# A change to a kernel

A Trainium2 kernel in raw Bass. Each change is traced through the code before it is run; then its result is given, and at the end why.

## The inputs

From the reference program:

~~~python
D_MODEL = 2048
BATCH = 1
SEQ = 512
DEPTH = 1
D_HEAD = 64
N_ATTN_HEADS = D_MODEL // 256
D_VALUE = 2 * D_HEAD
ATTN_WIDTH = N_ATTN_HEADS * D_VALUE
CONV_WIDTH = D_MODEL // 2
CONV_SIZE = 3
Q_BLOCK = 128
ROPE_THETA = 10000.0
NORM_EPS = 1e-5
DEEPNORM_ALPHA = (2.0 * DEPTH) ** 0.25
DEEPNORM_BETA = (8.0 * DEPTH) ** -0.25
SEG_WIDTHS = (ATTN_WIDTH, ATTN_WIDTH, ATTN_WIDTH, ATTN_WIDTH,
              CONV_WIDTH, CONV_WIDTH, CONV_WIDTH, CONV_WIDTH,
              D_MODEL, D_MODEL)
IN_WIDTH = sum(SEG_WIDTHS)
SEG_SPLITS = tuple(int(v) for v in np.cumsum(SEG_WIDTHS)[:-1])
kernel_name = "hybrid_diffattn_shortconv_gated_deepnorm"
_drawn_inputs = setup_inputs
def setup_inputs(seed: int = 0) -> dict:
    key = jax.random.key(seed)
    ks = jax.random.split(key, 20)
    f32 = jnp.float32
    L, D = DEPTH, D_MODEL
    nrm = lambda k, shape: jax.random.normal(k, shape, f32)
    x = nrm(ks[0], (BATCH, SEQ, D))
    c = nrm(ks[1], (BATCH, D))
    positions = jnp.broadcast_to(jnp.arange(SEQ, dtype=jnp.int32), (BATCH, SEQ))
    w_mod = nrm(ks[2], (L, D, 3 * D)) * (0.2 * D ** -0.5)
    b_mod = nrm(ks[3], (L, 3 * D)) * 0.02
    col_scale = jnp.concatenate([
        jnp.full((w,), DEEPNORM_BETA if i in (2, 6) else 1.0, f32)
        for i, w in enumerate(SEG_WIDTHS)])
    w_in = nrm(ks[4], (L, D, IN_WIDTH)) * (D ** -0.5) * col_scale
    lq1 = nrm(ks[5], (L, D_HEAD)) * 0.1
    lk1 = nrm(ks[6], (L, D_HEAD)) * 0.1
    lq2 = nrm(ks[7], (L, D_HEAD)) * 0.1
    lk2 = nrm(ks[8], (L, D_HEAD)) * 0.1
    subln_gain = 1.0 + 0.02 * nrm(ks[9], (L, D_VALUE))
    conv_w = nrm(ks[10], (L, CONV_SIZE, CONV_WIDTH)) * (CONV_SIZE ** -0.5)
    w_proj_a = nrm(ks[11], (L, ATTN_WIDTH, D)) * (DEEPNORM_BETA * ATTN_WIDTH ** -0.5)
    w_proj_b = nrm(ks[12], (L, CONV_WIDTH, D)) * (DEEPNORM_BETA * CONV_WIDTH ** -0.5)
    w_out = nrm(ks[13], (L, D, D)) * (DEEPNORM_BETA * D ** -0.5)
    ln_gain = 1.0 + 0.02 * nrm(ks[14], (L, D))
    ln_bias = 0.02 * nrm(ks[15], (L, D))
    return {"x": x, "c": c, "positions": positions, "w_mod": w_mod, "b_mod": b_mod,
            "w_in": w_in, "lambda_q1": lq1, "lambda_k1": lk1, "lambda_q2": lq2,
            "lambda_k2": lk2, "subln_gain": subln_gain, "conv_w": conv_w,
            "w_proj_a": w_proj_a, "w_proj_b": w_proj_b, "w_out": w_out,
            "ln_gain": ln_gain, "ln_bias": ln_bias}
def setup_inputs(seed=0):
    import zlib
    import numpy as np
    out = dict(_drawn_inputs(seed))
    spreads = {}
    factors = {'b_mod': 8.0,
     'lambda_q1': 200.0,
     'lambda_k1': 8.0,
     'lambda_q2': 8.0,
     'lambda_k2': 8.0,
     'subln_gain': 111.29,
     'conv_w': 4.026,
     'w_proj_a': 3.367,
     'w_proj_b': 4.109,
     'ln_gain': 21.425,
     'ln_bias': 21.331}
    for name, (base, spread) in spreads.items():
        noise = np.random.default_rng([zlib.crc32(name.encode()), seed]).standard_normal(out[name].shape)
        drawn = base * np.exp(spread * noise) if base else spread * noise
        out[name] = __import__('jax').numpy.asarray(drawn.astype(out[name].dtype))
    for name, factor in factors.items():
        out[name] = (out[name] * factor).astype(out[name].dtype)
    return out
~~~

## The kernel

This version passes the check below. Parts that the changes do not touch are left out, as marked.

~~~python
from contextlib import ExitStack
import itertools
import numpy as np
import concourse.bass as bass
from concourse import mybir
F32 = mybir.dt.float32
F32R = mybir.dt.float32r
I32 = mybir.dt.int32
ALU = mybir.AluOpType
ACT = mybir.ActivationFunctionType
AX = mybir.AxisListType
P = 128
D = 2048
T = 512
KT = D // P
HEADS = 8
DH = 64
SEG = 1024
NT = T // P
COLS = 512
GATE_A, GATE_B = 8 * SEG, 8 * SEG + D
EPS = 1e-5
ALPHA = 2.0 ** 0.25
LAMBDA_INIT = 0.8 - 0.6
BIG = 3.0e38
RAW_START = 4
BASE = 1
GROUPS = 8
G_COLS = 2 * P
MOD_CHUNKS = 4
MOD_STEPS = 4
SCALE_SLOTS = 8
# ... lines 33 to 46 stand in the diff
HEAD0 = HQ + 8
FIRST_BLOCKS = 4
G_TILES = 3
# ... lines 50 to 55 left out
FULL, SHORT = 2, 2
LATE_TILES = FULL * 4
S0, S_BLOCK0 = B0 + FULL * MERGE_HALVES, B_BLOCK0 + FULL * MERGE_BLOCKS
# ... lines 59 to 65 stand in the diff
TURNED_AT = {3: (0, 0), 2: (1, 0), 0: (1, 384), 1: (2, 0)}
PROB_AT = {3: 0, 2: 512, 0: 896, 1: 1024}
PACKED = 1280
# ... lines 69 to 78 left out
def decoder_block(nc, x, xT, cT, positions, w_mod, b_mod, b_cols, w_in, lams, gain, conv_w, w_tail,
                  ln_gain, ln_bias, consts, out):
    ctx = ExitStack()
    with ctx:
        def sb(name, shape, dt=F32, scope=None):
            return (scope or ctx).enter_context(nc.sbuf_tensor(name, shape, dt))
        def sem(name):
            return ctx.enter_context(nc.semaphore(name))
# ... lines 87 to 96 left out
        neg_lam = sb("neg_lam", [P, 1])
        row_max = sb("row_max", [P, 8])
        neg_max = sb("neg_max", [P, 8])
        row_sum = sb("row_sum", [P, 8])
# ... lines 101 to 120 stand in the diff
            place.close()
# ... lines 122 to 128 stand in the diff
                                        ("lam_in", [P, 4, DH], F32)])
        (bias_acc, bias_w, ya, gate_in, q_raw, q_rot, k_raw, k_rot, g_b, v_hi, z_a, e_a, prob0, prob1,
         prob_t, o_f, prod, mix) = stage([
            ("bias_acc", [P, SPILLED * P], F32), ("bias_w", [P, COLS], F32), ("ya", [P, HEADS, T], F32), ("gate_in", [P, D // 2], F32),
# ... lines 133 to 139 left out
        _, q_hi, q_lo, k_hi, k_lo, v_lo, _, pt_lo, pt_hi = stage([
# ... lines 141 to 145 left out
        _, sq_hi, sq_lo = stage([("before_sq", [P, (4 + HEADS) * T + D // 2 + 8 * T + 2 * PACKED], F32),
                                 ("sq_hi", [P, T], F32R), ("sq_lo", [P, T], F32R)])
        cb_f, cc_f = prob1[:, 0:T], prob1[:, T:2 * T]
# ... lines 149 to 157 stand in the diff
        g_raw = nc.dram_tensor("g_raw", (SPILLED * P, T), F32, kind="Internal").ap().rearrange(
            "(n p) t -> p n t", p=P)
        g_late = nc.dram_tensor("g_late", (HEADS * P, T), F32, kind="Internal").ap().rearrange(
            "(n p) t -> p n t", p=P)
        def scale_in(c):
            at = (c % SCALE_SLOTS) * MOD_STEPS * G_COLS
            return w_mod_in[:, at:at + MOD_STEPS * G_COLS].rearrange("p (k c) -> p k c", k=MOD_STEPS)
        def shift_in(d):
            at = (d % SHIFT_SLOTS) * MOD_STEPS * COLS
            return w_mod_in[:, at:at + MOD_STEPS * COLS].rearrange("p (k c) -> p k c", k=MOD_STEPS)
# ... lines 168 to 173 stand in the diff
        small_in = sem("small_in")
        ones_set = sem("ones_set")
# ... lines 176 to 207 left out
        raw_landed = [sem("raw_landed0"), sem("raw_landed1")]
        hi_ready = sem("hi_ready")
        lo_ready = sem("lo_ready")
        half_done = sem("half_done")
        bank_full = [sem(f"bank_full{n}") for n in range(3)]
        bank_drained = [sem(f"bank_drained{n}") for n in range(4)]
# ... lines 214 to 239 left out
        ya_done = sem("ya_done")
# ... lines 241 to 249 stand in the diff
        y_ready = sem("y_ready")
# ... lines 251 to 254 left out
        def _(pool):
            def store(n, first, tiles, source):
                pool.dma_start(g_raw[:, first:first + tiles, :], source).then_inc(g_stored[n], 16)
# ... lines 258 to 301 left out
            pool.wait_ge(late_stored, 16 * HEADS)
# ... lines 303 to 308 stand in the diff
                sp.wait_ge(lo_ready, i * (2 * per) + (2 * (u - 1) + RAW_START))
            def head_unit(s, col, raw_slot):
                rows = w_in[s * 4 * P:(s + 1) * 4 * P, :]
                for n, group in enumerate((0, SEG, GATE_B + LATE_TILES * P, 3 * SEG)):
                    sp.dma_start(raw[:, raw_slot, :, n * P:(n + 1) * P],
                                 rows[:, bass.ds(col + group, P)].rearrange("(k p) c -> p k c", p=P)
                                 ).then_inc(raw_landed[raw_slot], 16)
# ... lines 316 to 323 left out
            def first_tile(k):
                sp.dma_start(x_in[:, k, :], xT[k * P:(k + 1) * P, :]).then_inc(x_landed[0] if k else first_x, 16)
                row = w_in[k * P:(k + 1) * P, GATE_A:GATE_A + (4 + G_TILES) * P]
# ... lines 327 to 347 left out
            def plain_unit(w, r, col, i, per, unit):
                wait_raw(i, per, unit)
                sp.dma_start(raw[:, unit % 2], w[r * 4 * P:(r + 1) * 4 * P, bass.ds(col, COLS)].rearrange(
                    "(k p) c -> p k c", p=P)).then_inc(raw_landed[unit % 2], 64)
# ... lines 352 to 437 left out
            with sp.Fori(0, FULL) as i:
                for s in range(4):
                    plain_unit(w_in, s, i * COLS + GATE_B, i, 6, B0 // 2 + s)
                for s in (4, 5):
                    plain_unit(w_tail, s + 2, i * COLS, i, 6, B0 // 2 + s)
# ... lines 443 to 452 stand in the diff
            sp.wait_ge(stored, 16 * Y_COUNT[-1])
        @block.scalar
        def _(act):
            def copy(dst, src):
                return act.activation(dst, src, ACT.Copy)
# ... lines 458 to 463 left out
            def round_at(first, i, per, s):
                act.wait_ge(half_done, i * per + (first + s - LEAD + BASE))
                round_raw(first + s, i, per)
# ... lines 467 to 652 left out
            for s in range(MERGE_HALVES):
                round_at(A0, 0, 0, s + LEAD)
                if s == 7:
                    for n in range(4):
# ... lines 657 to 661 left out
                        act.activation(h[:, SPILLED + n, :], acc[:, n, :], ACT.Sigmoid
                                       ).then_inc(bank_drained[n], 1)
            for e in range(ENDS):
                for s in range(4):
                    round_at(A_END0, 0, 0, 4 * e + s + LEAD)
                    if s == 0:
                        act.wait_ge(bias_ready, 1)
                        act.wait_ge(g_back[e], 16)
# ... lines 670 to 678 stand in the diff
                    if s == 7:
                        act.wait_ge(y_split, 2 * HEADS)
                        for n in range(4):
                            act.wait_ge(h_ready, i * 4 + BASE)
                            if n < 3:
                                act.wait_ge(bank_full[n], i * 2 + (B_BLOCK0 + 1))
                            else:
                                act.wait_ge(half_done, i * MERGE_HALVES + (B0 + 8 + BASE))
                            act.activation(sig_b[:, n, :], acc[:, n, :], ACT.Sigmoid
# ... lines 688 to 725 stand in the diff
            def own(ins):
                ins.then_inc(step, 1)
                count[1] += 1
            def settle(i=0, per=0):
                dve.wait_ge(step, i * per + (count[0] + count[1]))
            def close(per, times=1):
                assert per == count[1], (per, count)
                count[0] += per * times
                count[1] = 0
            def lo_half(first, i, per, s):
                dve.wait_ge(hi_ready, i * per + (first + s + 1))
                f = first + s
                width = G_TILES * P if f < 2 * GROUPS and f % 2 else COLS
                ins = dve.tensor_tensor(w_lo[:, f % SLOTS, :, 0:width],
                                        raw[:, (f // 2) % 2, 2 * (f % 2):2 * (f % 2) + 2, 0:width],
                                        w_hi[:, f % SLOTS, :, 0:width].bitcast(F32), ALU.subtract)
                ins.then_inc(lo_ready, 1)
# ... lines 743 to 750 left out
            def sum_chunk(q, n, rows, width, sums):
                for a in range(MOD_STEPS):
                    e = MOD_STEPS * (MOD_CHUNKS * q + n) + a
                    dst = mod_sum[:, q % 2, a % sums, 0:width]
                    scale = c_col[:, MOD_STEPS * n + a:MOD_STEPS * n + a + 1]
# ... lines 756 to 1124 left out
            for n in range(4):
                dve.wait_ge(gate_reduced, 1)
                own(dve.tensor_scalar(gate[:, n * 512:(n + 1) * 512], misc[:, :] if n == 3 else sc[:, n, :],
                                      float(P), None, ALU.mult))
            dve.wait_ge(half_done, B0 + BASE)
# ... lines 1130 to 1139 stand in the diff
                for n in range(4):
                    if n < 3:
                        dve.wait_ge(bank_full[n], i * 2 + (B_BLOCK0 + 2))
                    else:
                        dve.wait_ge(half_done, i * MERGE_HALVES + (B0 + MERGE_HALVES + BASE))
                    dve.wait_ge(bank_drained[n], i * 2 + (B_BLOCK0 + 1 + BASE))
                    dve.tensor_tensor(sig_b[:, n, :], acc[:, n, :], sig_b[:, n, :], ALU.mult
                                      ).then_inc(bank_drained[n], 1)
                for n in range(4):
                    dve.wait_ge(bank_drained[n], i * 2 + (B_BLOCK0 + 2 + BASE))
                    tile = h[:, bass.ds(i * 4 + n, 1), :].rearrange("p a t -> p (a t)")
# ... lines 1151 to 1162 stand in the diff
                    else:
                        dve.wait_ge(half_done, S0 + 4 * (e + 1) + BASE)
                    dve.wait_ge(sig_ready, SPILLED + 4 * e + n + 1)
                    dve.tensor_tensor(sig_b[:, n, :], acc[:, n, :], sig_b[:, n, :], ALU.mult
                                      ).then_inc(bank_drained[n], 1)
                for n in range(4):
# ... lines 1169 to 1218 stand in the diff
                    dve.scalar_tensor_tensor(res[:, t, c0:c1], res[:, t, c0:c1], rstd[:, t:t + 1],
                                             ln_b[:, c0:c1], ALU.mult, ALU.add).then_inc(y_ready, 1)
        @block.tensor
        def _(pe):
            def three(dst, a_hi, a_lo, b_hi, b_lo, first, last):
                pe.matmul(dst, a_hi, b_hi, start=first, stop=False)
                pe.matmul(dst, a_hi, b_lo, start=False, stop=False)
                return pe.matmul(dst, a_lo, b_hi, start=False, stop=last)
            def half(first, i, per, s, block0, blocks, at, n_halves, m_hi, m_lo, tokens=False):
                pe.wait_ge(lo_ready, i * per + (first + s + 1 + RAW_START))
                slot = (first + s) % SLOTS
                for n in range(4):
                    if at == 0:
                        pe.wait_ge(bank_drained[n], i * blocks + block0 + BASE)
                    for kk in range(2):
                        k = 2 * at + kk
                        cols = slice(n * P, (n + 1) * P)
                        ends = at == 0 and kk == 0, at == n_halves - 1 and kk == 1
                        if tokens:
                            ins = three(acc[:, n, :], m_hi[:, k, cols], m_lo[:, k, cols],
                                        w_hi[:, slot, kk, :], w_lo[:, slot, kk, :], *ends)
                        else:
                            ins = three(acc[:, n, :], w_hi[:, slot, kk, cols], w_lo[:, slot, kk, cols],
                                        m_hi[:, k, :], m_lo[:, k, :], *ends)
                    if n == 3:
                        ins.then_inc(half_done, 1)
                    elif at == n_halves - 1:
                        ins.then_inc(bank_full[n], 1)
            def gate_half(g):
                f = 2 * g + 1
                pe.wait_ge(lo_ready, f + 1 + RAW_START)
                for n in range(G_TILES):
                    cols = slice(n * P, (n + 1) * P)
# ... lines 1252 to 1327 left out
            def attend(i, s):
# ... lines 1329 to 1352 left out
                if s == 6:
                    pe.wait_ge(v_split, i + 1)
                    pe.wait_ge(pt_ready, i + 1 + BASE)
                    for j in range(NT - 1):
                        at = slice(PROB_AT[3 - j], PROB_AT[3 - j] + T - j * P)
# ... lines 1358 to 1392 left out
            for n in range(4):
                dst = misc[:, :] if n == 3 else sc[:, n, :]
# ... lines 1395 to 1397 left out
            with pe.Fori(0, FULL) as i:
# ... lines 1399 to 1401 left out
                for s in range(8, 12):
                    half(B0, i, MERGE_HALVES, s, B_BLOCK0 + 1, 2, s - 8, 4, y_hi, y_lo)
# ... lines 1404 to 1432 stand in the diff
    from concourse.bass_utils import run_bass_kernel_spmd
# ... lines 1434 to 1452 left out
    ins, sent = {}, {}
# ... lines 1454 to 1456 left out
        ins[name] = nc.dram_tensor(f"in_{name}", v.shape, mybir.dt.from_np(v.dtype), kind="ExternalInput").ap()
# ... lines 1458 to 1461 left out
~~~

## The check

Each version is built for the chip and then run in the instruction-level simulator with its race detector on. The run must end, and the outputs must be finite and agree with the reference within bounds. A version can fail by a data race, a semaphore race, a deadlock, NaN or inf, wrong values, a read of memory that it has not written, or a refusal by the build. The simulator fills memory that was never written with NaN and refuses most reads of bytes that still belong to an earlier tile.

## Change 1, to the kernel above

~~~diff
--- before.py
+++ after.py
@@ -33,14 +33,12 @@
 SHIFT_SLOTS = 4
 SHIFTS = D // COLS
 SCALE_STEPS = GROUPS * MOD_CHUNKS * MOD_STEPS
-Y_PARTS = (((0, 1024), (1024, 2048)),) * (NT - 1) + (((0, 1024), (1024, 1664), (1664, 2048)),)
+Y_PARTS = (((0, 1024), (1024, 2048)), ((0, 1024), (1024, 1664), (1664, 2048)))
 Y_COUNT = tuple(itertools.accumulate(len(parts) for parts in Y_PARTS))
-SHARED = 2
 LEAD = 3
 SLOTS = 4
 HC_HALVES, HC_BLOCKS = 16, 2
 MERGE_HALVES, MERGE_BLOCKS = 12, 2
-OUT_HALVES, OUT_BLOCKS = 8, 1
 G2 = GROUPS * 2 + 2
 V0 = G2 + 8
 HQ = V0 + 16
@@ -59,7 +57,18 @@
 BIAS_PIECES = 6
 SHIFT_BEFORE = (G2 + 1, G2 + 4, G2 + 7, V0 + 3)
 O0, O_BLOCK0 = S0 + SHORT * 4, S_BLOCK0 + SHORT
-HALVES = O0 + (D // COLS) * OUT_HALVES
+A11_B11, S1_T1, S2_T2, S3_T3, A22_T4, A12_B21, S4_B22 = range(7)
+MID = D // 2
+HT = T // 2
+HK = KT // 2
+PIECES = {S1_T1: (0, 1), S2_T2: (1, 1), S3_T3: (0, 0), A22_T4: (1, 0), A12_B21: (1, 0), S4_B22: (1, 1)}
+LAST_ORDER = (4, 5, 6, 7, 0, 1, 2, 3)
+def step_of(m, i):
+    return O0 + HK * m + i
+def piece_of(m, i):
+    return HK * (m - 1) + i
+def t_count(m, i):
+    return HK * (m - 1) + i + 1
 PHASE_TILES = ((3, 2), (1, 0))
 SCORE_AT = {(0, 3): (0, 0), (0, 2): (1, 0), (1, 3): (2, 0), (1, 2): (3, 0),
             (0, 1): (0, 0), (0, 0): (0, 256), (1, 1): (1, 0), (1, 0): (1, 256)}
@@ -101,20 +110,25 @@
         stats = sb("stats", [P, NT, D // COLS, 6])
         mean_var = sb("mean_var", [P, NT, 2])
         rstd = sb("rstd", [P, NT])
-        sb("to_grid", [P, 4])
+        shifted = sb("shifted", [P, NT])
         raw = sb("raw", [P, 2, 4, COLS])
         w_hi = sb("w_hi", [P, SLOTS, 2, COLS], F32R)
         w_lo = sb("w_lo", [P, SLOTS, 2, COLS], F32R)
+        def stage(name_shapes):
+            scope = ExitStack()
+            made = [sb(n, s, d, scope) for n, s, d in name_shapes]
+            scope.close()
+            return made
+        a_hi, a_lo, chain = stage([("a_hi", [P, 2, HK, HT], F32R), ("a_lo", [P, 2, HK, HT], F32R),
+                                   ("chain", [P, HK, 2, COLS], F32)])
+        _, s3 = stage([("before_s3", [P, 3, HK, HT], F32), ("s3", [P, HK, HT], F32)])
+        _, ln_g, ln_b, x21, x11 = stage([("before_ln", [P, 4 * HK, HT], F32), ("ln_g", [P, D], F32),
+                                         ("ln_b", [P, D], F32), ("x21", [P, 2, MID], F32), ("x11", [P, 2, MID], F32)])
         act_hi = sb("act_hi", [P, KT, T], F32R)
         act_lo = sb("act_lo", [P, KT, T], F32R)
         gate = sb("gate", [P, D])
         cos = sb("cos", [P, T])
         sin = sb("sin", [P, T])
-        def stage(name_shapes):
-            scope = ExitStack()
-            made = [sb(n, s, d, scope) for n, s, d in name_shapes]
-            scope.close()
-            return made
         with ExitStack() as place:
             mod_sum = sb("mod_sum", [P, 2, 2, COLS], F32, place)
             g_out = sb("g_out", [P, 4, T], F32, place)
@@ -122,7 +136,7 @@
         with ExitStack() as place:
             sig_b = sb("sig_b", [P, 4, T], F32, place)
             place.close()
-        ln_g, ln_b = stage([("ln_g", [P, D], F32), ("ln_b", [P, D], F32)])
+        x_right, s_in = stage([("x_right", [P, 2, MID], F32), ("s_in", [P, HK, HT], F32)])
         yb = sb("yb", [P, HEADS, T])
         x_in, w_mod_in, lam_in = stage([("x_in", [P, KT, T], F32),
                                         ("w_mod_in", [P, SHIFT_SLOTS * MOD_STEPS * COLS], F32),
@@ -149,9 +163,9 @@
         z_b, e_b, o_sq, rms = q_raw, q_rot, k_raw, k_rot
         h, y_hi, y_lo = stage([("h", [P, KT, T], F32), ("y_hi", [P, HEADS, T], F32R),
                                ("y_lo", [P, HEADS, T], F32R)])
-        res, w_end_hi, w_end_lo, gated = stage([
-            ("res", [P, NT, D], F32), ("w_end_hi", [P, 2, 2, COLS], F32R), ("w_end_lo", [P, 2, 2, COLS], F32R),
-            ("gated", [P, NT, COLS], F32)])
+        _, res = stage([("before_res", [P, KT, T], F32), ("res", [P, NT, D], F32)])
+        w_end_hi, w_end_lo = stage([("w_end_hi", [P, HK // 2, 2, COLS], F32R), ("w_end_lo", [P, HK // 2, 2, COLS], F32R)])
+        gated = cos, sin
         acc = ctx.enter_context(nc.psum_tensor("acc", [P, 4, COLS], F32))
         sc = ctx.enter_context(nc.psum_tensor("sc", [P, 3, 512], F32))
         misc = ctx.enter_context(nc.psum_tensor("misc", [P, 512], F32))
@@ -168,6 +182,29 @@
         def scores(m, t, first, last):
             b, c0 = SCORE_AT[m, t]
             return misc[:, c0 + first:c0 + last] if b == 3 else sc[:, b, c0 + first:c0 + last]
+        def ring(r):
+            return raw[:, (r // 2) % 2, 2 * (r % 2):2 * (r % 2) + 2, :]
+        def bank(m, j):
+            if m % 2 == 0:
+                return acc[:, j, :]
+            return misc[:, :] if j == 3 else sc[:, j, :]
+        def quarter_of(name, tok, c):
+            r, q = {"C11": (0, 0), "C12": (0, 1), "C21": (1, 0), "C22": (1, 1)}[name]
+            return res[:, 2 * r + tok, q * MID + c * COLS:q * MID + (c + 1) * COLS]
+        def row_of(name, tok):
+            r, q = {"C11": (0, 0), "C12": (0, 1), "C21": (1, 0), "C22": (1, 1)}[name]
+            return res[:, 2 * r + tok, q * MID:(q + 1) * MID]
+        def activations(m, b):
+            ks, late = slice(4 * b, 4 * b + 4), slice(HK + 4 * b, HK + 4 * b + 4)
+            if m == A11_B11:
+                return h[:, ks, 0:HT]
+            if m == A22_T4:
+                return h[:, late, HT:T]
+            if m == A12_B21:
+                return h[:, late, 0:HT]
+            if m == S3_T3:
+                return s3[:, ks, :]
+            return s_in[:, ks, :]
         ident = cst[:, C_IDENT:C_IDENT + P]
         mask = cst[:, C_MASK:C_MASK + P]
         b_in = sem("b_in")
@@ -241,9 +278,26 @@
         yb_done = sem("yb_done")
         y_split = sem("y_split")
         h_ready = sem("h_ready")
-        h_hi_ready = sem("h_hi_ready")
-        h_split = sem("h_split")
-        late_in = sem("late_in")
+        chain_in = [sem(f"chain_in{n}") for n in range(4)]
+        piece_in = [sem(f"piece_in{n}") for n in range(SLOTS)]
+        t_made = sem("t_made")
+        s_made = sem("s_made")
+        a_hi_ready = sem("a_hi_ready")
+        a_lo_ready = sem("a_lo_ready")
+        m_full = sem("m_full")
+        m_copied = sem("m_copied")
+        m_added = sem("m_added")
+        c_made = sem("c_made")
+        c_gated = sem("c_gated")
+        x_parts = {name: sem(f"x_{name}_in") for name in ("C11", "C12", "C21", "C22")}
+        x_scaled = sem("x_scaled")
+        x_used = sem("x_used")
+        left_made = sem("left_made")
+        ln_in = sem("ln_in")
+        shift_made = sem("shift_made")
+        z_made = sem("z_made")
+        normed = sem("normed")
+        stored_late = sem("stored_late")
         step = sem("step")
         var_ready = sem("var_ready")
         std_ready = sem("std_ready")
@@ -303,6 +357,64 @@
             for e in range(SHORT):
                 pool.wait_ge(h_ready, LATE_TILES + 4 * e + BASE)
                 pool.dma_start(sig_b[:, :, :], g_late[:, 4 * e:4 * e + 4, :]).then_inc(late_back[e], 16)
+            def wait_piece(r):
+                pool.wait_ge(piece_in[r % SLOTS], 16 * (r // SLOTS + 1))
+            for i in range(HK):
+                wait_piece(piece_of(S1_T1, i))
+                pool.wait_ge(chain_in[i // 2], 16)
+                pool.wait_ge(lo_ready, step_of(A11_B11, i) + 1 + RAW_START)
+                pool.tensor_tensor(chain[:, i], ring(piece_of(S1_T1, i)), chain[:, i], ALU.subtract).then_inc(t_made, 1)
+            for i in range(HK):
+                wait_piece(piece_of(S2_T2, i))
+                pool.wait_ge(t_made, t_count(S1_T1, i))
+                pool.wait_ge(lo_ready, step_of(S1_T1, i) + 1 + RAW_START)
+                pool.tensor_tensor(chain[:, i], ring(piece_of(S2_T2, i)), chain[:, i], ALU.subtract).then_inc(t_made, 1)
+            for i in range(HK):
+                wait_piece(piece_of(S3_T3, i))
+                pool.wait_ge(t_made, t_count(S2_T2, i))
+                at = ring(piece_of(S3_T3, i))
+                pool.tensor_tensor(at, chain[:, i], at, ALU.subtract).then_inc(t_made, 1)
+            pool.wait_ge(m_added, 4)
+            pool.wait_ge(m_copied, 8)
+            for tok in range(2):
+                pool.tensor_tensor(row_of("C12", tok), row_of("C21", tok), row_of("C22", tok), ALU.add).then_inc(c_made, 1)
+            for i in range(HK):
+                wait_piece(piece_of(A22_T4, i))
+                pool.wait_ge(t_made, t_count(S3_T3, i))
+                pool.wait_ge(lo_ready, step_of(S2_T2, i) + 1 + RAW_START)
+                pool.tensor_tensor(chain[:, i], chain[:, i], ring(piece_of(A22_T4, i)), ALU.subtract).then_inc(t_made, 1)
+            pool.wait_ge(m_added, 8)
+            for tok in range(2):
+                pool.tensor_tensor(row_of("C22", tok), row_of("C22", tok), row_of("C21", tok), ALU.add).then_inc(c_made, 1)
+            def times_gate(name, q):
+                for tok in range(2):
+                    pool.tensor_tensor(row_of(name, tok), row_of(name, tok), gate[:, q * MID:(q + 1) * MID], ALU.mult
+                                       ).then_inc(c_gated, 1)
+            pool.wait_ge(c_made, 4)
+            times_gate("C22", 1)
+            times_gate("C12", 1)
+            pool.wait_ge(x_scaled, 1)
+            pool.wait_ge(c_gated, 4)
+            for tok in range(2):
+                pool.tensor_tensor(row_of("C12", tok), row_of("C12", tok), x_right[:, tok, :], ALU.add
+                                   ).then_inc(left_made, 1)
+            pool.wait_ge(m_added, 12)
+            times_gate("C21", 0)
+            pool.wait_ge(m_added, 16)
+            times_gate("C11", 0)
+            pool.wait_ge(ln_in, 32)
+            for n, t in enumerate((2, 3)):
+                pool.wait_ge(z_made, n + 1)
+                for c0 in (0, MID):
+                    pool.tensor_tensor(res[:, t, c0:c0 + MID], res[:, t, c0:c0 + MID], ln_g[:, c0:c0 + MID], ALU.mult
+                                       ).then_inc(normed, 1)
+                for e, c0 in enumerate((0, MID)):
+                    pool.wait_ge(normed, 4 * n + e + 1)
+                    pool.tensor_tensor(res[:, t, c0:c0 + MID], res[:, t, c0:c0 + MID], ln_b[:, c0:c0 + MID], ALU.add
+                                       ).then_inc(normed, 1)
+                pool.wait_ge(normed, 4 * n + 4)
+                pool.dma_start(out[t * P:(t + 1) * P, :], res[:, t, :]).then_inc(stored_late, 16)
+            pool.wait_ge(stored_late, 32)
         @block.sync
         def _(sp):
             def wait_raw(i, per, u):
@@ -443,10 +555,48 @@
             for e in range(SHORT):
                 for s in range(2):
                     plain_unit(w_tail, 6 + s, (FULL + e) * COLS, 0, 0, S0 // 2 + 2 * e + s)
-            with sp.Fori(0, D // COLS) as i:
-                for s in range(4):
-                    plain_unit(w_tail, s, i * COLS, i, 4, O0 // 2 + s)
-            for t in range(NT):
+            sp.wait_ge(half_done, S0 + BASE)
+            for n in range(4):
+                sp.dma_start(chain[:, 2 * n:2 * n + 2, :, :].rearrange("p k a c -> p k (a c)"),
+                             w_tail[2 * n * P:2 * (n + 1) * P, 0:MID].rearrange("(k p) c -> p k c", p=P)
+                             ).then_inc(chain_in[n], 16)
+            def piece(m, i):
+                r = piece_of(m, i)
+                if r < SLOTS:
+                    f = O0 - SLOTS + (r - O0) % SLOTS
+                    sp.wait_ge(lo_ready, f + 1 + RAW_START)
+                else:
+                    before, e = (r - SLOTS) // HK + 1, (r - SLOTS) % HK
+                    if before in (S3_T3, A12_B21):
+                        sp.wait_ge(lo_ready, step_of(before, e) + 1 + RAW_START)
+                    else:
+                        sp.wait_ge(t_made, t_count(before, e))
+                row, col = PIECES[m]
+                k = row * HK + (LAST_ORDER[i] if m == S4_B22 else i)
+                sp.dma_start(ring(r), w_tail[k * P:(k + 1) * P, col * MID:(col + 1) * MID].rearrange(
+                    "p (a c) -> p a c", a=2)).then_inc(piece_in[r % SLOTS], 16)
+            def x_part(dst, name, r, q):
+                sp.dma_start(dst, x[2 * r * P:2 * (r + 1) * P, q * MID:(q + 1) * MID].rearrange(
+                    "(t p) c -> p t c", p=P)).then_inc(x_parts[name], 16)
+            for m in range(S1_T1, S4_B22 + 1):
+                for i in range(HK):
+                    piece(m, i)
+                    if (m, i) == (S2_T2, 3):
+                        sp.wait_ge(h_ready, KT + BASE)
+                        x_part(x_right[:, :, :], "C22", 1, 1)
+                    if (m, i) == (A12_B21, 4):
+                        sp.wait_ge(lo_ready, step_of(A22_T4, HK - 1) + 1 + RAW_START)
+                        x_part(x21[:, :, :], "C21", 1, 0)
+                    if (m, i) == (A12_B21, 5):
+                        sp.wait_ge(x_used, 2)
+                        x_part(x_right[:, :, :], "C12", 0, 1)
+                    if (m, i) == (A12_B21, 6):
+                        sp.dma_start(ln_g[:, :], ln_gain.broadcast_to([P, D])).then_inc(ln_in, 16)
+                    if (m, i) == (A12_B21, 7):
+                        sp.dma_start(ln_b[:, :], ln_bias.broadcast_to([P, D])).then_inc(ln_in, 16)
+                    if (m, i) == (S4_B22, 3):
+                        x_part(x11[:, :, :], "C11", 0, 0)
+            for t in range(2):
                 for n, (c0, c1) in enumerate(Y_PARTS[t]):
                     sp.wait_ge(y_ready, Y_COUNT[t] - len(Y_PARTS[t]) + n + 1)
                     sp.dma_start(out[t * P:(t + 1) * P, c0:c1], res[:, t, c0:c1]).then_inc(stored, 16)
@@ -670,9 +820,47 @@
                         for n in range(4 * e, 4 * e + 4):
                             act.activation(h[:, n, :], h[:, n, :], ACT.Sigmoid, bias=mod[:, KT + n:KT + n + 1]
                                            ).then_inc(sig_ready, 1)
-            def h_hi(k):
-                act.wait_ge(h_ready, 4 * (k // 4 + 1) + BASE)
-                copy(act_hi[:, k, :], h[:, k, :]).then_inc(h_hi_ready, 1)
+            def out_hi(m, i):
+                f = step_of(m, i)
+                if m == A11_B11:
+                    act.wait_ge(chain_in[i // 2], 16)
+                    source = chain[:, i]
+                elif m in (S1_T1, S2_T2, A22_T4):
+                    act.wait_ge(t_made, t_count(m, i))
+                    source = chain[:, i]
+                else:
+                    r = piece_of(m, i)
+                    if m == S3_T3:
+                        act.wait_ge(t_made, t_count(m, i))
+                    else:
+                        act.wait_ge(piece_in[r % SLOTS], 16 * (r // SLOTS + 1))
+                    source = ring(r)
+                place = w_hi[:, f % SLOTS]
+                if m == S4_B22 and i < HK // 2:
+                    act.wait_ge(a_lo_ready, 2 * A12_B21 + 2)
+                    act.wait_ge(s_made, 6)
+                    place = w_end_hi[:, i]
+                elif m == S4_B22:
+                    act.wait_ge(half_done, f - 2 * SLOTS + 1 + BASE)
+                else:
+                    act.wait_ge(half_done, f - LEAD + BASE)
+                copy(place, source).then_inc(hi_ready, 1)
+            def hi_part(m, b):
+                if m == A11_B11:
+                    act.wait_ge(half_done, S0 + BASE)
+                    act.wait_ge(h_ready, 4 * (b + 1) + BASE)
+                if m >= 2:
+                    act.wait_ge(half_done, step_of(m - 1, 0) + BASE)
+                if m in (S1_T1, S2_T2, S4_B22, S3_T3):
+                    act.wait_ge(s_made, {S1_T1: 0, S2_T2: 2, S4_B22: 4, S3_T3: 6}[m] + b + 1)
+                copy(a_hi[:, m % 2, 4 * b:4 * b + 4, :], activations(m, b)).then_inc(a_hi_ready, 1)
+            def keep(m, name):
+                for j in range(4):
+                    if j < 3:
+                        act.wait_ge(m_full, 3 * m + j + 1)
+                    else:
+                        act.wait_ge(half_done, step_of(m + 1, 0) + BASE)
+                    copy(quarter_of(name, j // 2, j % 2), bank(m, j)).then_inc(m_copied, 1)
             with act.Fori(0, FULL) as i:
                 for s in range(MERGE_HALVES):
                     round_at(B0, i, MERGE_HALVES, s + LEAD)
@@ -688,38 +876,70 @@
                                            ).then_inc(bank_drained[n], 1)
             for e in range(SHORT):
                 for s in range(4):
-                    round_at(S0, 0, 0, 4 * e + s + LEAD)
+                    if 4 * e + s + LEAD < 4 * SHORT:
+                        round_at(S0, 0, 0, 4 * e + s + LEAD)
+                    else:
+                        out_hi(A11_B11, 4 * e + s + LEAD - 4 * SHORT)
                     if s == 0:
                         act.wait_ge(late_back[e], 16)
                         for n in range(4):
                             act.activation(sig_b[:, n, :], sig_b[:, n, :], ACT.Sigmoid).then_inc(sig_ready, 1)
-                    if e == 0:
-                        act.wait_ge(half_done, S0 + BASE)
-                        h_hi(2 * s)
-                        h_hi(2 * s + 1)
-                    else:
-                        h_hi(8 + s)
-            for k in range(KT - 4, KT):
-                h_hi(k)
-            act.wait_ge(half_done, O0 + BASE)
-            act.wait_ge(h_split, KT)
-            act.dma_start(res[:, :, :], x.rearrange("(t p) d -> p t d", p=P)).then_inc(late_in, 16)
-            act.dma_start(ln_g[:, :], ln_gain.broadcast_to([P, D])).then_inc(late_in, 16)
-            act.dma_start(ln_b[:, :], ln_bias.broadcast_to([P, D])).then_inc(late_in, 16)
-            with act.Fori(0, D // COLS - 1) as i:
-                for s in range(OUT_HALVES):
-                    round_at(O0, i, OUT_HALVES, s + LEAD)
-            last = D // COLS - 1
-            for s in range(LEAD, SHARED + SLOTS):
-                round_at(O0, last, OUT_HALVES, s)
-            for n in range(2):
-                f = O0 + last * OUT_HALVES + SHARED + SLOTS + n
-                act.wait_ge(raw_landed[(f // 2) % 2], 64 * (f // 4 + 1))
-                copy(w_end_hi[:, n], raw[:, (f // 2) % 2, 2 * n:2 * n + 2, :]).then_inc(hi_ready, 1)
-            for t in range(NT):
-                act.wait_ge(var_ready, t + 1)
+                    elif e == 0 and s < 3:
+                        hi_part(A11_B11, s - 1)
+            out_hi(A11_B11, 3)
+            hi_part(S1_T1, 0)
+            out_hi(A11_B11, 4)
+            hi_part(S1_T1, 1)
+            for i in range(5, HK):
+                out_hi(A11_B11, i)
+            for i in range(5):
+                out_hi(S1_T1, i)
+            keep(A11_B11, "C11")
+            hi_part(S2_T2, 0)
+            out_hi(S1_T1, 5)
+            hi_part(S2_T2, 1)
+            for i in (6, 7):
+                out_hi(S1_T1, i)
+            for i in range(5):
+                out_hi(S2_T2, i)
+            keep(S1_T1, "C22")
+            out_hi(S2_T2, 5)
+            hi_part(S3_T3, 0)
+            out_hi(S2_T2, 6)
+            hi_part(S3_T3, 1)
+            out_hi(S2_T2, 7)
+            for m in (S3_T3, A22_T4):
+                for i in range(5):
+                    out_hi(m, i)
+                hi_part(m + 1, 0)
+                out_hi(m, 5)
+                hi_part(m + 1, 1)
+                for i in (6, 7):
+                    out_hi(m, i)
+            for i in range(4):
+                out_hi(A12_B21, i)
+            act.wait_ge(x_parts["C12"], 16)
+            act.activation(x_right[:, :, :], x_right[:, :, :], ACT.Copy, scale=ALPHA).then_inc(x_scaled, 1)
+            out_hi(A12_B21, 4)
+            hi_part(S4_B22, 0)
+            out_hi(A12_B21, 5)
+            hi_part(S4_B22, 1)
+            for i in (6, 7):
+                out_hi(A12_B21, i)
+            for i in range(HK):
+                out_hi(S4_B22, i)
+            def root(n, t):
+                act.wait_ge(var_ready, n + 1)
                 act.activation(rstd[:, t:t + 1], mean_var[:, t, 1:2], ACT.Sqrt, bias=eps_col[:, 0:1]
                                ).then_inc(std_ready, 1)
+            for n, t in enumerate((2, 3)):
+                root(n, t)
+            for n, t in enumerate((2, 3)):
+                act.wait_ge(shift_made, n + 1)
+                act.activation(res[:, t, :], res[:, t, :], ACT.Identity, scale=rstd[:, t:t + 1],
+                               bias=shifted[:, t:t + 1]).then_inc(z_made, 1)
+            for t in range(2):
+                root(2 + t, t)
         @block.vector
         def _(dve):
             count = [0, 0]
@@ -1130,10 +1350,70 @@
             dve.wait_ge(yb_done, HEADS + BASE)
             split_y(yb)
             close(4 + HEADS)
-            def h_lo(k):
-                dve.wait_ge(h_hi_ready, k + 1)
-                dve.tensor_tensor(act_lo[:, k, :], h[:, k, :], act_hi[:, k, :].bitcast(F32), ALU.subtract
-                                  ).then_inc(h_split, 1)
+            def out_lo(m, i):
+                f = step_of(m, i)
+                dve.wait_ge(hi_ready, f + 1)
+                source = chain[:, i] if m in (A11_B11, S1_T1, S2_T2, A22_T4) else ring(piece_of(m, i))
+                end = m == S4_B22 and i < HK // 2
+                dve.tensor_tensor(w_end_lo[:, i] if end else w_lo[:, f % SLOTS], source,
+                                  (w_end_hi[:, i] if end else w_hi[:, f % SLOTS]).bitcast(F32), ALU.subtract
+                                  ).then_inc(lo_ready, 1)
+            def lo_part(m, b):
+                dve.wait_ge(a_hi_ready, 2 * m + b + 1)
+                ks = slice(4 * b, 4 * b + 4)
+                dve.tensor_tensor(a_lo[:, m % 2, ks, :], activations(m, b), a_hi[:, m % 2, ks, :].bitcast(F32),
+                                  ALU.subtract).then_inc(a_lo_ready, 1)
+            def sums_of_h(m, b):
+                ks, late = slice(4 * b, 4 * b + 4), slice(HK + 4 * b, HK + 4 * b + 4)
+                if m == S1_T1:
+                    dve.wait_ge(h_ready, HK + 4 * b + 4 + BASE)
+                    ins = dve.tensor_tensor(s_in[:, ks, :], h[:, ks, HT:T], h[:, late, HT:T], ALU.add)
+                if m == S2_T2:
+                    dve.wait_ge(a_lo_ready, 2 * S1_T1 + b + 1)
+                    ins = dve.tensor_tensor(s_in[:, ks, :], s_in[:, ks, :], h[:, ks, 0:HT], ALU.subtract)
+                if m == S4_B22:
+                    dve.wait_ge(a_lo_ready, 2 * S2_T2 + b + 1)
+                    ins = dve.tensor_tensor(s_in[:, ks, :], h[:, late, 0:HT], s_in[:, ks, :], ALU.subtract)
+                if m == S3_T3:
+                    dve.wait_ge(half_done, step_of(S2_T2, 0) + BASE)
+                    ins = dve.tensor_tensor(activations(m, b), h[:, ks, 0:HT], h[:, ks, HT:T], ALU.subtract)
+                ins.then_inc(s_made, 1)
+            def wait_full(m, j):
+                if j < 3:
+                    dve.wait_ge(m_full, 3 * m + j + 1)
+                else:
+                    dve.wait_ge(half_done, step_of(m + 1, 0) + BASE)
+            def add_product(m):
+                for j in range(4):
+                    c11, c21 = quarter_of("C11", j // 2, j % 2), quarter_of("C21", j // 2, j % 2)
+                    wait_full(m, j)
+                    if m == S2_T2:
+                        dve.wait_ge(m_copied, j + 1)
+                        ins = dve.tensor_tensor(c21, bank(m, j), c11, ALU.add)
+                    if m == S3_T3:
+                        dve.wait_ge(c_made, 2)
+                        dve.wait_ge(m_added, j + 1)
+                        ins = dve.tensor_tensor(c21, bank(m, j), c21, ALU.add)
+                    if m == A22_T4:
+                        dve.wait_ge(c_made, 4)
+                        dve.wait_ge(m_added, 4 + j + 1)
+                        ins = dve.tensor_tensor(c21, c21, bank(m, j), ALU.subtract)
+                    if m == A12_B21:
+                        dve.wait_ge(m_copied, j + 1)
+                        ins = dve.tensor_tensor(c11, bank(m, j), c11, ALU.add)
+                    ins.then_inc(m_added, 1)
+            def with_x(name, x_tile, gated_before):
+                dve.wait_ge(x_parts[name], 16)
+                for tok in range(2):
+                    dve.wait_ge(c_gated, gated_before + tok + 1)
+                    dve.scalar_tensor_tensor(row_of(name, tok), x_tile[:, tok, :], ALPHA, row_of(name, tok),
+                                             ALU.mult, ALU.add).then_inc(x_used, 1)
+            def stats_of(name, used):
+                r, q = {"C11": (0, 0), "C21": (1, 0), "C22": (1, 1)}[name]
+                for tok in range(2):
+                    dve.wait_ge(x_used, used + tok + 1)
+                    for c in range(2):
+                        own(dve.bn_stats(stats[:, 2 * r + tok, 2 * q + c, :], quarter_of(name, tok, c)))
             with dve.Fori(0, FULL) as i:
                 for s in range(MERGE_HALVES):
                     lo_half(B0, i, MERGE_HALVES, s + LEAD)
@@ -1151,12 +1431,14 @@
                     dve.tensor_tensor(tile, tile, sig_b[:, n, :], ALU.add).then_inc(h_ready, 1)
             for e in range(SHORT):
                 for s in range(4):
-                    lo_half(S0, 0, 0, 4 * e + s + LEAD)
-                    if e == 0:
-                        h_lo(2 * s)
-                        h_lo(2 * s + 1)
+                    if 4 * e + s + LEAD < 4 * SHORT:
+                        lo_half(S0, 0, 0, 4 * e + s + LEAD)
                     else:
-                        h_lo(8 + s)
+                        out_lo(A11_B11, 4 * e + s + LEAD - 4 * SHORT)
+                    if e == 0 and s in (1, 2):
+                        lo_part(A11_B11, s - 1)
+                if e == 1:
+                    sums_of_h(S1_T1, 0)
                 for n in range(4):
                     if n < 3:
                         dve.wait_ge(bank_full[n], S_BLOCK0 + e + 1)
@@ -1169,50 +1451,97 @@
                     dve.wait_ge(bank_drained[n], S_BLOCK0 + e + 1 + BASE)
                     tile = h[:, LATE_TILES + 4 * e + n, :]
                     dve.tensor_tensor(tile, tile, sig_b[:, n, :], ALU.add).then_inc(h_ready, 1)
-            for k in range(KT - 4, KT):
-                h_lo(k)
-            OUT_STEPS = 2 * NT
-            def residual(i, tiles, base):
-                cols = bass.ds(i * COLS, COLS)
-                for t in tiles:
-                    if t < 3:
-                        dve.wait_ge(bank_full[t], i + (O_BLOCK0 + 1))
-                    else:
-                        dve.wait_ge(half_done, i * OUT_HALVES + (O0 + OUT_HALVES + BASE))
-                    dve.wait_ge(h_split, KT)
-                    dve.tensor_tensor(gated[:, t, :], acc[:, t, :], gate[:, cols], ALU.mult
-                                      ).then_inc(bank_drained[t], 1)
-                dve.wait_ge(late_in, 48)
-                for t in tiles:
-                    dve.wait_ge(bank_drained[t], i + (O_BLOCK0 + 1 + BASE))
-                    own(dve.scalar_tensor_tensor(res[:, t, cols], res[:, t, cols], ALPHA,
-                                                 gated[:, t, :], ALU.mult, ALU.add))
-                for t in tiles:
-                    dve.wait_ge(step, base + (count[0] + count[1] - (len(tiles) - 1)))
-                    own(dve.bn_stats(stats[:, t, bass.ds(i, 1), :].rearrange("p a b -> p (a b)"),
-                                     res[:, t, cols]))
-            with dve.Fori(0, D // COLS - 1) as i:
-                for s in range(OUT_HALVES):
-                    lo_half(O0, i, OUT_HALVES, s + LEAD)
-                residual(i, range(NT), i * OUT_STEPS)
-            close(OUT_STEPS, D // COLS - 1)
-            last = D // COLS - 1
-            for s in range(LEAD, SHARED + SLOTS):
-                lo_half(O0, last, OUT_HALVES, s)
-            for n in range(2):
-                f = O0 + last * OUT_HALVES + SHARED + SLOTS + n
-                dve.wait_ge(hi_ready, f + 1)
-                dve.tensor_tensor(w_end_lo[:, n], raw[:, (f // 2) % 2, 2 * n:2 * n + 2, :],
-                                  w_end_hi[:, n].bitcast(F32), ALU.subtract).then_inc(lo_ready, 1)
-            for t in range(NT):
-                residual(last, (t,), 0)
+            out_lo(A11_B11, 3)
+            sums_of_h(S1_T1, 1)
+            out_lo(A11_B11, 4)
+            lo_part(S1_T1, 0)
+            out_lo(A11_B11, 5)
+            lo_part(S1_T1, 1)
+            out_lo(A11_B11, 6)
+            for b in range(2):
+                sums_of_h(S2_T2, b)
+            out_lo(A11_B11, 7)
+            for i in range(5):
+                out_lo(S1_T1, i)
+            lo_part(S2_T2, 0)
+            out_lo(S1_T1, 5)
+            lo_part(S2_T2, 1)
+            out_lo(S1_T1, 6)
+            for b in range(2):
+                sums_of_h(S4_B22, b)
+            out_lo(S1_T1, 7)
+            for i in range(5):
+                out_lo(S2_T2, i)
+            sums_of_h(S3_T3, 0)
+            out_lo(S2_T2, 5)
+            sums_of_h(S3_T3, 1)
+            out_lo(S2_T2, 6)
+            lo_part(S3_T3, 0)
+            out_lo(S2_T2, 7)
+            lo_part(S3_T3, 1)
+            for m in (S3_T3, A22_T4):
+                for i in range(5):
+                    out_lo(m, i)
+                add_product(m - 1)
+                out_lo(m, 5)
+                lo_part(m + 1, 0)
+                out_lo(m, 6)
+                lo_part(m + 1, 1)
+                out_lo(m, 7)
+            out_lo(A12_B21, 0)
+            with_x("C22", x_right, 0)
+            out_lo(A12_B21, 1)
+            stats_of("C22", 0)
+            for i in (2, 3, 4):
+                out_lo(A12_B21, i)
+            add_product(A22_T4)
+            out_lo(A12_B21, 5)
+            lo_part(S4_B22, 0)
+            out_lo(A12_B21, 6)
+            lo_part(S4_B22, 1)
+            out_lo(A12_B21, 7)
+            for i in range(4):
+                out_lo(S4_B22, i)
+            def spread(t):
+                dve.bn_aggr(mean_var[:, t, :], stats[:, t, :, :]).then_inc(var_ready, 1)
+            with_x("C21", x21, 4)
+            stats_of("C21", 2)
+            settle()
+            for t in (2, 3):
+                spread(t)
+            for i in range(4, HK):
+                out_lo(S4_B22, i)
+            add_product(A12_B21)
+            for n, t in enumerate((2, 3)):
+                dve.wait_ge(std_ready, n + 1)
+                own(dve.reciprocal(rstd[:, t:t + 1], rstd[:, t:t + 1]))
+            settle()
+            for t in (2, 3):
+                dve.scalar_tensor_tensor(shifted[:, t:t + 1], mean_var[:, t, 0:1], -1.0, rstd[:, t:t + 1],
+                                         ALU.mult, ALU.mult).then_inc(shift_made, 1)
+            with_x("C11", x11, 6)
+            stats_of("C11", 4)
+            dve.wait_ge(left_made, 2)
+            for j in range(4):
+                t, c = divmod(j, 2)
+                wait_full(S4_B22, j)
+                last = quarter_of("C12", t, c)
+                own(dve.tensor_tensor(gated[c][:, :], bank(S4_B22, j), gate[:, MID + c * COLS:MID + (c + 1) * COLS],
+                                      ALU.mult))
                 settle()
-                dve.bn_aggr(mean_var[:, t, :], stats[:, t, :, :]).then_inc(var_ready, 1)
+                own(dve.tensor_tensor(last, gated[c][:, :], last, ALU.add))
+                settle()
+                own(dve.bn_stats(stats[:, t, 2 + c, :], last))
+                if c == 0:
+                    continue
+                settle()
+                spread(t)
                 for c0, c1 in Y_PARTS[t]:
-                    dve.wait_ge(var_ready, t + 1)
+                    dve.wait_ge(var_ready, 2 + t + 1)
+                    dve.wait_ge(ln_in, 32)
                     own(dve.scalar_tensor_tensor(res[:, t, c0:c1], res[:, t, c0:c1], mean_var[:, t, 0:1],
                                                  ln_g[:, c0:c1], ALU.subtract, ALU.mult))
-                dve.wait_ge(std_ready, t + 1)
+                dve.wait_ge(std_ready, 2 + t + 1)
                 own(dve.reciprocal(rstd[:, t:t + 1], rstd[:, t:t + 1]))
                 settle()
                 for c0, c1 in Y_PARTS[t]:
@@ -1404,29 +1733,42 @@
             for e in range(SHORT):
                 for s in range(4):
                     half(S0, 0, 0, 4 * e + s, S_BLOCK0 + e, 0, s, 4, y_hi, y_lo)
-            with pe.Fori(0, D // COLS - 1) as i:
-                for s in range(OUT_HALVES):
-                    pe.wait_ge(h_split, 2 * s + 2)
-                    half(O0, i, OUT_HALVES, s, O_BLOCK0, 1, s, 8, act_hi, act_lo, tokens=True)
-            last = D // COLS - 1
-            for s in range(SHARED):
-                half(O0, last, OUT_HALVES, s, O_BLOCK0, 1, s, 8, act_hi, act_lo, tokens=True)
-            for t in range(NT):
-                for s in range(SHARED, OUT_HALVES):
-                    pe.wait_ge(lo_ready, O0 + last * OUT_HALVES + s + 1 + RAW_START)
-                    n = s - SHARED - SLOTS
-                    hi, lo = ((w_end_hi[:, n], w_end_lo[:, n]) if n >= 0
-                              else (w_hi[:, (O0 + s) % SLOTS], w_lo[:, (O0 + s) % SLOTS]))
-                    for kk in range(2):
-                        k = 2 * s + kk
-                        cols = slice(t * P, (t + 1) * P)
-                        ins = three(acc[:, t, :], act_hi[:, k, cols], act_lo[:, k, cols],
-                                    hi[:, kk, :], lo[:, kk, :],
-                                    False, s == OUT_HALVES - 1 and kk == 1)
-                if t < 3:
-                    ins.then_inc(bank_full[t], 1)
-                else:
-                    ins.then_inc(half_done, OUT_HALVES - SHARED)
+            def out_products(m, i, j, hi, lo, k):
+                tok, c = divmod(j, 2)
+                cols = slice(tok * P, (tok + 1) * P)
+                ins = three(bank(m, j), a_hi[:, m % 2, k, cols], a_lo[:, m % 2, k, cols], hi[:, c, :], lo[:, c, :],
+                            i == 0, i == HK - 1)
+                if i == HK - 1 and j < 3:
+                    ins.then_inc(m_full, 1)
+                elif j == 3 and (m < S4_B22 or i == HK - 1):
+                    ins.then_inc(half_done, 1 if m < S4_B22 else HK)
+            def wait_bank(m, j):
+                if m == A11_B11:
+                    pe.wait_ge(bank_drained[j], S_BLOCK0 + SHORT + BASE)
+                elif m in (S2_T2, S3_T3):
+                    pe.wait_ge(m_copied, 4 * (m - 2) + j + 1)
+                elif m > S3_T3:
+                    pe.wait_ge(m_added, 4 * (m - 4) + j + 1)
+            for m in range(S4_B22):
+                for i in range(HK):
+                    f = step_of(m, i)
+                    pe.wait_ge(lo_ready, f + 1 + RAW_START)
+                    if i % 4 == 0:
+                        pe.wait_ge(a_lo_ready, 2 * m + i // 4 + 1)
+                    for j in range(4):
+                        if i == 0:
+                            wait_bank(m, j)
+                        out_products(m, i, j, w_hi[:, f % SLOTS], w_lo[:, f % SLOTS], i)
+            pe.wait_ge(a_lo_ready, 2 * S4_B22 + 2)
+            for j in range(4):
+                wait_bank(S4_B22, j)
+                for i in range(HK):
+                    f = step_of(S4_B22, i)
+                    if j == 0:
+                        pe.wait_ge(lo_ready, f + 1 + RAW_START)
+                    hi, lo = ((w_end_hi[:, i], w_end_lo[:, i]) if i < HK // 2
+                              else (w_hi[:, f % SLOTS], w_lo[:, f % SLOTS]))
+                    out_products(S4_B22, i, j, hi, lo, LAST_ORDER[i])
 def kernel(x, c, positions, w_mod, b_mod, w_in, lambda_q1, lambda_k1, lambda_q2, lambda_k2,
            subln_gain, conv_w, w_proj_a, w_proj_b, w_out, ln_gain, ln_bias):
     import concourse.bacc as bacc
~~~

### Trace

**1. The diff, hunk by hunk.**
- Constants: `Y_PARTS` shrinks to two token tiles; `OUT_HALVES`/`HALVES` go; seven product names (A11_B11=0, S1_T1=1, S2_T2=2, S3_T3=3, A22_T4=4, A12_B21=5, S4_B22=6), `HK`=8, `step_of`, `piece_of`, `t_count`, `PIECES`.
- SBUF: `to_grid` becomes `shifted`; `a_hi`, `a_lo`, `chain`, `s3`, `ln_g`, `ln_b`, `x21`, `x11` go over `act_hi`/`act_lo`; `x_right`, `s_in` over `sig_b`/`yb`; `res` moves up by 32 KiB; `w_end_*` goes over `h`; `gated` is `cos, sin`.
- Helpers `ring`, `bank`, `quarter_of`, `activations`; new semaphores.
- - Pool: forms the T matrices, quarter sums, gating, and applies `ln_g` and `ln_b` to tiles 2 and 3 and stores them.
- Sync: `chain` loads, 48 `piece` loads, x parts, gains, two output tiles.
- Scalar, vector, tensor: the output product is rewritten as seven half-size products.

**2. Algebra.** A11 is `h[:, ks, 0:HT]`, A12 `h[:, late, 0:HT]`, A21 `h[:, ks, HT:T]`, A22 `h[:, late, HT:T]`. The sums give S1=A21+A22, S2=S1−A11, S4=A12−S2, S3=A11−A21. `chain` starts as B11; T1=B12−B11, T2=B22−T1, T3=`chain`−ring=T2−B11=B22−B12, T4=T2−B21. C21 collects P1+P6+P7−P4, C12 is P1+P6+P5 plus the last product, C22 is P1+P6+P7+P5, and C11 is P1+P2. This is the seven-product scheme with correct signs.

**3. Overlays.** `a_hi` takes 0 to 16 KiB, `a_lo` 16 to 32, `chain` 32 to 64. `s3` lies at 24 to 32, which is `a_lo[:, 1]`. Does its write hit live S1 data? `dve.wait_ge(half_done, step_of(S2_T2, 0) + BASE)` means every S1 step has finished, and `lo_part` later works on `s3` in place, element for element. `act_hi` ends with the B loop, and both `sp.wait_ge(half_done, S0 + BASE)` and the one in `hi_part` cover that.

`w_end_hi/lo` are 16 KiB each over all 32 KiB of `h`. The last reader of `h` is `lo_part(A12_B21, 1)`, and `act.wait_ge(a_lo_ready, 2 * A12_B21 + 2)` is 12, exactly that increment. `res` covers `y_hi/y_lo`, first written after `m_full`, which follows the SHORT matmuls. These hold.

**4. PSUM banks.** Product m=2 reuses `acc`: `m_copied` j+1. For m=3, `m_copied` 4+j+1 covers the copies of P5. For m=4, 5, 6, `m_added` j+1, 4+j+1, 8+j+1 match `add_product(2)`, `(3)`, `(4)`. Does m=1 need a wait on `sc`/`misc`, which the gate code used? The vector reads of the gate precede its later `lo_half` work, and PE waits on `lo_ready` from that work before these steps, so they are ordered. GpSimd touches only SBUF here, consistent with the PSUM page of the Trainium skill, which bars it from PSUM.

**5. Ring loads, first trips.** `sp` runs `for m in range(S1_T1, S4_B22 + 1)` and `for i in range(HK)`, so r runs from 0 to 47. For r=0..3 the wait is `lo_ready` for f=O0−4+(r−O0)%4, the last SHORT half in the same quarter of `raw`. For r=4, `(r - SLOTS) // HK + 1` = 1 and e=0: the previous holder is S1 piece 0, freed by pool's subtraction, and `t_made` ≥ `t_count(1, 0)` = 1. This agrees with the first pool increment.

**6. Ring loads, middle trips.** r=20 (m=3, i=4): before=(16)//8+1=3, e=0. S3's piece holds T3 in place and is freed by the low-part subtraction, so `lo_ready` at `step_of(3, 0) + 1 + RAW_START` is right. r=28 (m=4, i=4): before=4, e=0, `t_made` ≥ 8·3+1 = 25, the first T4 increment. r=36 (m=5, i=4): before=5, `lo_ready` branch.

**7. Ring loads, last trips.** r=40..43 (m=6, i=0..3): before=(36..39)//8+1=5, e=4..7, `lo_ready` again, reachable. r=44 (m=6, i=4): r−SLOTS=40, 40//8+1=6, e=0. So `before` is S4_B22 itself. Is 6 in `(S3_T3, A12_B21)`? It is not; the tuple holds 3 and 5. The else branch therefore executes `sp.wait_ge(t_made, t_count(before, e))` with `t_count(6, 0)` = 8·5+0+1 = 41.

How high can `t_made` go? It is incremented only by pool, in four loops of eight: S1_T1 (1 to 8), S2_T2 (9 to 16), S3_T3 (17 to 24), A22_T4 (25 to 32). Nothing makes a T for A12_B21 or S4_B22, whose right factors are raw pieces. The semaphore is new in this diff, so the left-out passing lines do not touch it, and these counts carry no `BASE`. The maximum is 32, and 41 is never met.

**8. What hangs.** `sp` stops before S4 piece 4. Its four remaining pieces are never issued and its two output tiles never leave. `piece_in[0]` has had r=0, 4, ..., 40, eleven loads, so 176. The scalar engine's `out_hi(S4_B22, 4)` waits for `16 * (44 // 4 + 1)` = 192 and stops. On the vector engine `out_lo(S4_B22, 4)` waits on `hi_ready` and stops. PE waits on `lo_ready` for that step while still on j=0 of the last product. Pool stops at `m_added` 16, since `add_product(A12_B21)` comes after the stuck `out_lo`. No other engine can release `t_made`.

**9. Earlier faults?** Operand slots `a_*[m % 2]` wait for `step_of(m - 1, 0)`, so product m−2 is finished. `w_hi` slots wait f−3 plus BASE, so f−4 is finished. Chain updates T1, T2 and T4 each wait for `lo_ready` of the product that reads the old value. `x21`, `ln_g` and `ln_b` reach `chain` after `lo_ready` of A22 step 7. `x_right` waits for `h_ready` KT+BASE, after the last `sig_b` read, and its second load for `x_used` 2. No race or unwritten read shows up before the stop.

**10. Weighing.** The overlays, algebra and banks hold where traced. The wait for `t_made` ≥ 41 against a maximum of 32 holds on every schedule and precedes all final outputs. The forecast is a hang at the fifth piece of the last product.

Verdict before the run: it deadlocks (chance of passing: 3 in 100).

### Result

The version deadlocked.

~~~text
DeadlockException: Deadlock detected!
simulate(): machine quiescent with 46 timeline(s) still parked — deadlock:
  core 0 I-2020: parked on SemWait { wait: SyncWait { sync_type: semaphore, id: 204, ant_name: Some("piece_in0"), wait_mode: sem_ge_imm, wait_value: Some(192), wait_reg: None }, receive_overhead_ns: 4 }
  core 0 I-341: parked on SemWait { wait: SyncWait { sync_type: semaphore, id: 214, ant_name: Some("m_added"), wait_mode: sem_ge_imm, wait_value: Some(16), wait_reg: None }, receive_overhead_ns: 35 }
  core 0 I-3842: parked on SemWait { wait: SyncWait { sync_type: semaphore, id: 159, ant_name: Some("hi_ready"), wait_mode: sem_ge_imm, wait_value: Some(279), wait_reg: None }, receive_overhead_ns: 7 }
  core 0 I-7895: parked on SemWait { wait: SyncWait { sync_type: semaphore, id: 160, ant_name: Some("lo_ready"), wait_mode: sem_ge_imm, wait_value: Some(283), wait_reg: None }, receive_overhead_ns: 29 }
[cut]
~~~

## Trying a fix

Step 7 found it: `piece` sends r=44 to 47 into the `t_made` branch with counts 41 to 44, while four loops give 32. The message agrees: `piece_in0` 192 is r=44, `hi_ready` 279 and `lo_ready` 283 are step 278. Raw pieces need the `lo_ready` branch; `S4_B22` is missing there.

~~~diff
--- before.py
+++ after.py
@@ -568,5 +568,5 @@
                 else:
                     before, e = (r - SLOTS) // HK + 1, (r - SLOTS) % HK
-                    if before in (S3_T3, A12_B21):
+                    if before in (S3_T3, A12_B21, S4_B22):
                         sp.wait_ge(lo_ready, step_of(before, e) + 1 + RAW_START)
                     else:
~~~

For r=44 to 47 the wait becomes `lo_ready` at `step_of(S4_B22, e)`, e=0 to 3. The vector engine reaches those four before `out_lo(S4_B22, 4)`, and each follows the scalar engine's read of the same ring quarter. The remaining counts close: `m_added` 16, `c_gated` 8, `x_used` 6, `var_ready` 4, `y_ready` 5. The risk is a race or wrong values in the tail, which the hang kept from running. Chance of passing: 85 in 100.

The patched version passed the check.

The pass confirms that adding `S4_B22` to the tuple closes the hang, and that the tail it hid ends without a reported race and with values within bounds; the patched version was not run on a chip. It cures the fault: each awaited low-part subtraction is the last read of the ring quarter to be refilled. Nothing of the change is given up, and no printed line shows another place to mend.

## Why change 1 failed

The deciding rule comes from the code's counts: a wait for at least a count is unsatisfiable when the count exceeds the total of the increments that the program can make. A chip would hang too (not run); the Trainium skill's page "Debugging Trainium Hangs" names unsatisfiable semaphore waits as a cause. Before the change, `plain_unit` called `wait_raw`, whose printed `sp.wait_ge(lo_ready, ...)` counts low-part subtractions and takes no branch on the phase.

The trace in hindsight. The forecast was right, and for the real cause: step 7 decided it, and the message bears out step 8's chain on the scalar, vector, tensor and Pool engines; that `sp` waits for `t_made` follows from the code. One sentence of step 9 is too wide: for `S4_B22` with `i` of 4 or more, `out_hi` waits for `f - 2 * SLOTS + 1 + BASE`, so step f−8 is finished and f−4 need not be. That is enough, because for `i` from 4 to 7 step f−4 is one of the product's first four, which hold their weights in `w_end_hi`; it has no part in the hang. Step 4's answer for `sc`/`misc` before product 1 leans on code partly left out. The failing run stopped early, so it does not settle the accesses after the stop, such as the reuse of those `w_hi` slots; the patched version, which differs only in the tuple, cleared them in the simulator alone.

To carry over. When a ring's reuse wait is chosen by which phase last held the slot, evaluate that choice for every phase, the final one reusing its own slots included, and compare the awaited count with the total of all increments.
